# One layer: short convolution, gated linear attention and a feed-forward block

A Trainium2 kernel in Tile, and a series of changes to it. Each change is traced through the code, then its result is given.

The kernel normalises 1024 rows of 1024 features, computes short-convolution channels and four gated linear attention heads, projects them, and applies a gated feed-forward block. Most products split each operand into a high part and a remainder and run three matmul passes into PSUM tiles of two banks, from a pool of four slots. The heads and convolution tiles are generators, and `feature_chunk` pops queued closures from `between` after its k steps, so that head work is issued among the projection matmuls. The feed-forward matrices are combined into block sums, many of them staged in DRAM, and most of the last products are collected in row tiles `y` before the final normalisation and the residual add. Dependencies between engines come from the framework, which tracks accesses to each tile and inserts the waits.

## The inputs

The reference program's inputs, by name, type and shape:

~~~text
x: float32 [1, 1024, 1024]
norm_mix_pre: float32 [1, 1024]
norm_mix_post: float32 [1, 1024]
norm_ffn_pre: float32 [1, 1024]
norm_ffn_post: float32 [1, 1024]
w_in: float32 [1, 1024, 3104]
conv_a: float32 [1, 3, 512]
gate_up_fwd: float32 [1, 16, 256]
gate_bias_fwd: float32 [1, 256]
gate_up_bwd: float32 [1, 16, 256]
gate_bias_bwd: float32 [1, 256]
gla_head_norm: float32 [1, 128]
w_out: float32 [1, 1024, 1024]
w_up: float32 [1, 1024, 5632]
conv_ffn: float32 [1, 3, 5632]
w_down: float32 [1, 2816, 1024]
~~~

## The kernel

This version passes the check below. Parts that the changes do not touch are left out, as marked.

~~~python
from contextlib import ExitStack
import concourse.bass as bass
import concourse.tile as tile
from concourse import mybir
from concourse.masks import make_identity
from concourse._compat import with_exitstack
F32 = mybir.dt.float32
F32R = mybir.dt.float32r
I32 = mybir.dt.int32
AF = mybir.ActivationFunctionType
ALU = mybir.AluOpType
PSUM = bass.MemoryType.PSUM
DRAM = bass.MemoryType.DRAM
P = 128
D = 1024
L = 1024
KT = D // P
NT = L // P
HALF = 512
HEADS = 4
DK = 64
DV = 128
CH = 64
NC = L // CH
RANK = 16
FF = 2816
NFC = FF // P
EPS = 1e-6
O_GB, O_GC, O_GV, O_Q, O_K, O_V, O_GO, O_LR = 0, 512, 1024, 1536, 1792, 2048, 2560, 3072
VR = 544
VH = VR // 2
NQ = NFC // 2
NG = -(-NFC // 4)
N_IDLE = 26
# ... lines 35 to 55 left out
):
# ... lines 57 to 63 left out
    edge = ctx.enter_context(tc.tile_pool(name="edge", bufs=1, side="right"))
    edge.tile([P, 56], F32, tag="fill", name="fill_r")
    cpool = ctx.enter_context(tc.tile_pool(name="cpool", bufs=1))
    actp = ctx.enter_context(tc.tile_pool(name="actp", bufs=4))
    ypool = ctx.enter_context(tc.tile_pool(name="ypool", bufs=8))
    wpool = ctx.enter_context(tc.tile_pool(name="wpool", bufs=6))
    rawp = ctx.enter_context(tc.tile_pool(name="rawp", bufs=3))
    psp = ctx.enter_context(tc.tile_pool(name="psp", bufs=4, space=PSUM))
    dramp = ctx.enter_context(tc.tile_pool(name="dramp", bufs=8, space=DRAM))
    def ps_tile(name):
        return psp.tile([P, 1024], F32, tag="ps", name=name)
    def act_tile(name):
        return actp.tile([P, KT, HALF], F32R, tag="act", name=name)
    wu_d = dramp.tile([P, 4, 4, HALF], F32, tag="wud", name="wud", bufs=1)
    wu_p = {c: dramp.tile([P, 4, 4, P], F32, tag="wup", name=f"wup{c}", bufs=2) for c in (4, 5)}
    wd_d = [dramp.tile([P, 4, HALF], F32, tag="wdd", name=f"wdd{q}", bufs=NQ) for q in range(NQ)]
    def row_tile(name):
        return ypool.tile([P, D], F32, tag="y", name=name)
    def up_begin(k, tile, after):
        t = [tile(f"wu{k}{x}").rearrange("p (a n) -> p a n", a=2) for x in "gv"]
        for c, w in zip((0, FF), t):
            if after is not None:
                nc.gpsimd.tensor_copy(w[:, 0, 0:1], after)
            load = nc.gpsimd.dma_start(out=w, in_=w_up[:, k::4, c : c + HALF])
        loads.append(load)
        return t
    def block_sums(ag, av):
        nc.gpsimd.tensor_add(av[:, 1], av[:, 0], av[:, 1])
        nc.gpsimd.tensor_sub(av[:, 0], ag[:, 0], av[:, 0])
        nc.gpsimd.tensor_sub(ag[:, 0], av[:, 1], ag[:, 0])
        nc.gpsimd.tensor_sub(ag[:, 1], ag[:, 1], ag[:, 0])
    def up_end(k, ag, av):
        block_sums(ag, av)
        nc.gpsimd.dma_start(out=wu_d[:, 1:3, k, :], in_=av)
        nc.gpsimd.dma_start(out=wu_d[:, 0:4:3, k, :], in_=ag)
    def pair_begin(c, tile, after):
        t = [tile(f"wp{c}{x}") for x in "gv"]
        for o, w in zip((c, NFC + c), t):
            if after is not None:
                nc.gpsimd.tensor_copy(w[:, 0:1], after)
            v = w.rearrange("p (k n) -> p k n", n=P)
            for ks in (slice(0, 4), slice(4, KT)):
                load = nc.gpsimd.dma_start(out=v[:, ks], in_=w_up[:, ks, o * P : (o + 1) * P])
        loads.append(load)
        return [w.rearrange("p (a n) -> p a n", a=2) for w in t]
    def pair_end(c, ag, av):
        block_sums(ag, av)
        nc.gpsimd.dma_start(out=wu_p[c][:, 1:3].rearrange("p a k n -> p a (k n)"), in_=av)
        nc.gpsimd.dma_start(out=wu_p[c][:, 0:4:3].rearrange("p a k n -> p a (k n)"), in_=ag)
    def down_begin(q, tile, after):
        w1, w2 = (tile(f"wd{2 * q + i}r") for i in range(2))
        for i, w in enumerate((w1, w2)):
            if after is not None:
                nc.gpsimd.tensor_copy(w[:, 0:1], after)
            load = nc.gpsimd.dma_start(out=w, in_=w_down[(2 * q + i) * P : (2 * q + i + 1) * P, :])
        loads.append(load)
        return w1, w2
    def down_end(q, w1, w2):
        lo, hi = slice(0, HALF), slice(HALF, D)
        nc.gpsimd.tensor_sub(w1[:, lo], w1[:, hi], w1[:, lo])
        nc.gpsimd.tensor_sub(w1[:, hi], w2[:, hi], w1[:, hi])
        nc.gpsimd.tensor_sub(w2[:, hi], w2[:, hi], w1[:, lo])
        nc.gpsimd.tensor_sub(w2[:, lo], w2[:, lo], w2[:, hi])
        for i, w in enumerate((w1, w2)):
            nc.gpsimd.dma_start(out=wd_d[q][:, 2 * i : 2 * i + 2, :].rearrange("p a t -> p (a t)"), in_=w)
    def border_tile(name):
        return wpool.tile([P, D], F32R, tag="w", name=name).bitcast(F32)
# ... lines 131 to 133 left out
    def side(tile=row_tile, after=None, ahead=0):
        if jobs:
            begin, end, i = jobs.pop(0)
            begun.append((end, i, begin(i, tile, after)))
        while len(begun) > ahead:
            end, i, t = begun.pop(0)
            with tc.issue_after(loads[-1].ins) if ahead else ExitStack():
                end(i, *t)
    NPB = 21
    eps = cpool.tile([P, 1], F32, tag="eps", name="eps")
    prm = cpool.tile([P, P + NPB], F32, tag="prm", name="prm")
    ident = cpool.tile([P, P], F32, tag="ident", name="ident")
    make_identity(nc, ident)
    nc.vector.memset(eps, EPS)
    small = ctx.enter_context(tc.tile_pool(name="small", bufs=4))
    small.tile([P, 32], F32, tag="fill", name="fill_l", bufs=1)
    pinned = [False]
    def keep(ins):
        return tc.keep_in_program_order(ins) if pinned[0] else ins
    def rstd_of(ss, width, rest=None):
        n = ss.shape[1]
        v = small.tile([P, n], F32, tag=f"rv{n}", name="rv")
        a = small.tile([P, n], F32, tag=f"rs{n}", name="rs")
        t = small.tile([P, n], F32, tag=f"rt{n}", name="rt")
        bias = eps[:, 0:1] if rest is None else rest
        keep(nc.scalar.activation(a, ss, AF.Ln, bias=bias, scale=1.0 / width))
        keep(nc.vector.tensor_scalar(v, ss, 1.0 / width, bias, op0=ALU.mult, op1=ALU.add))
        keep(nc.scalar.activation(a, a, AF.Exp, scale=-0.5))
        if n == 1:
            keep(nc.vector.scalar_tensor_tensor(t, a, v[:, 0:1], a, op0=ALU.mult, op1=ALU.mult))
        else:
            nc.vector.tensor_mul(t, a, a)
            nc.vector.tensor_mul(t, t, v)
        keep(nc.vector.tensor_scalar(t, t, -0.5, 1.5, op0=ALU.mult, op1=ALU.add))
        keep(nc.vector.tensor_mul(a, a, t))
        return a
    def gain_tile(pool, g, name, bufs):
        t = pool.tile([P, D], F32, tag=name, name=name, bufs=bufs)
        nc.sync.dma_start(out=t, in_=g[0:1, :].broadcast_to([P, D]))
        return t
    def split_weight(raw, shape, name, pool=None, tag="w"):
        pool = pool or wpool
        hi = pool.tile(shape, F32R, tag=tag, name=name + "h")
        lo = pool.tile(shape, F32R, tag=tag, name=name + "l")
        nc.scalar.copy(hi, raw)
        nc.vector.tensor_sub(lo, raw, hi.bitcast(F32))
        return hi, lo
    def load_cols(pieces, name):
        n = sum(w for _, _, w in pieces)
        raw = rawp.tile([P, KT, n], F32, tag="raw", name=name + "r")
        o = 0
        for src, c0, w in pieces:
            nc.sync.dma_start(out=raw[:, :, o : o + w], in_=src[:, :, c0 : c0 + w])
            o += w
        return split_weight(raw, [P, KT, n], name)
    def act_table(name):
        tc.keep_in_program_order(nc.scalar.preload_act_table_set(name))
    def feature_chunk_halves(w, act, name, apart=False):
        wh, wl = w
        ps = ps_tile(name)
        for hf in range(2):
            if apart and hf:
                ps = ps_tile(name + "b")
            o = ps[:, hf * HALF : (hf + 1) * HALF]
            xh, xl = act[hf]
            for k in range(KT):
                keep(nc.tensor.matmul(o, wh[:, k, :], xh[:, k, :], start=(k == 0), stop=False))
                keep(nc.tensor.matmul(o, wh[:, k, :], xl[:, k, :], start=False, stop=False))
                keep(nc.tensor.matmul(o, wl[:, k, :], xh[:, k, :], start=False, stop=(k == KT - 1)))
                if k == KT // 2 - 1:
                    yield
            yield ps
    between = []
    def feature_chunk(w, act, name):
        wh, wl = w
        ps = ps_tile(name)
        o = [ps[:, hf * HALF : (hf + 1) * HALF] for hf in range(2)]
        for k in range(KT):
            for a, wt in ((0, wh), (1, wh), (0, wl)):
                for hf in range(2):
                    nc.tensor.matmul(o[hf], wt[:, k, :], act[hf][a][:, k, :], start=(k == 0 and wt is wh and a == 0),
                                     stop=(k == KT - 1 and wt is wl))
            if between:
                between.pop(0)()
        return ps
    def transpose_steps(h, act, t, name, parts=1):
        hi, lo = act[t // 4]
        sl = slice((t % 4) * P, (t % 4 + 1) * P)
        pieces = []
        for i in range(parts):
            ks = slice(i * KT // parts, (i + 1) * KT // parts)
            ps = ps_tile(f"{name}_{i}")[:, 0 : D // parts].rearrange("p (k t) -> p k t", t=P)
            for k in range(ks.start, ks.stop):
                keep(nc.tensor.transpose(ps[:, k - ks.start, :], h[:, k * P : (k + 1) * P], ident))
            pieces.append((ks, ps))
        yield
        for ks, ps in pieces:
            keep(nc.scalar.copy(hi[:, ks, sl], ps))
        yield
        for ks, ps in pieces:
            keep(nc.vector.tensor_sub(lo[:, ks, sl], ps, hi[:, ks, sl].bitcast(F32)))
    def transpose_split(h, act, t, name, parts=1):
        for _ in transpose_steps(h, act, t, name, parts):
            pass
    hT = [(act_tile(f"hTh{i}"), act_tile(f"hTl{i}")) for i in range(2)]
    mix = ExitStack()
    gp = mix.enter_context(tc.tile_pool(name="gp", bufs=1))
    V = [gp.tile([P, HEADS * DV], F32, tag=f"V{t}", name=f"V{t}") for t in range(NT)]
    lrT = gp.tile([96, L], F32R, tag="lrT", name="lrT")
    yT = [None] * KT
    def swish_gate(h):
        w = load_cols([(w_in, O_GO + h * P, P)], f"go{h}")
        ps = feature_chunk(w, hT, f"pgo{h}")
        yT[4 + h] = ypool.tile([P, L], F32, tag="y", name=f"yT{4 + h}")
        nc.scalar.activation(yT[4 + h], ps, AF.Silu)
    act_table("natural_log_exp_and_others")
    with ExitStack() as n1:
        np_ = n1.enter_context(tc.tile_pool(name="np", bufs=2))
        xts = [np_.tile([P, D], F32, tag="x", name=f"x{t}", bufs=4) for t in range(NT)]
        lr96 = np_.tile([P, NT, 96], F32R, tag="lr96", name="lr96", bufs=1)
        def load_x(t):
            nc.sync.dma_start(out=xts[t], in_=x[t * P : (t + 1) * P, :])
        def load_vr(i):
            pool = rawp if i < 3 else np_
            raw = pool.tile([P, 2, VR], F32, tag="raw", name=f"vr{i}r", bufs=3 if i < 3 else 1)
            nc.sync.dma_start(out=raw[:, :, 0:512], in_=w_in[:, 2 * i : 2 * i + 2, O_V : O_V + 512])
            nc.sync.dma_start(out=raw[:, :, 512:VR], in_=w_in[:, 2 * i : 2 * i + 2, O_LR : O_LR + 32])
            return raw
# ... lines 262 to 268 left out
        stk = np_.tile([P, 2, P], F32, tag="stk", name="stk", bufs=1)
# ... lines 270 to 277 left out
        def vr_tiles(i):
            pool = wpool if i < 3 else np_
            return [pool.tile([P, 2, VR], F32R, tag="w", name=f"vr{i}{c}") for c in "hl"]
        vrw = [vr_tiles(i) for i in range(4)]
        def split_hi(i):
            keep(nc.scalar.copy(vrw[i][0], vraw[i]))
        def split_lo(i):
            keep(nc.vector.tensor_sub(vrw[i][1], vraw[i], vrw[i][0].bitcast(F32)))
        def norm_stats(t):
            hs[t] = h = np_.tile([P, D], F32, tag="h", name=f"h{t}")
            ss = small.tile([P, 1], F32, tag="ss", name=f"ss{t}")
            keep(nc.scalar.activation(h, xts[t], AF.Square, accum_out=ss))
            return rstd_of(ss, D)
        def norm_scale(t, rs, parts=1):
            for i in range(parts):
                r = slice(i * D // parts, (i + 1) * D // parts)
                keep(nc.vector.scalar_tensor_tensor(hs[t][:, r], xts[t][:, r], rs[:, 0:1], g1[:, r],
                                                    op0=ALU.mult, op1=ALU.mult))
# ... lines 296 to 314 left out
        def take(it, n):
            for _ in range(n):
                next(it, None)
# ... lines 318 to 343 left out
        order = [(k, i) for i in (0, 2, 1) for k in range(KT)]
        for t in range(1, NT):
            pv = proj_v(t, order)
            if t == 1:
                take(pv, 12)
            if t + 2 < NT:
                norm_scale(t + 2, norm_stats(t + 2))
            if t + 1 < NT:
                transpose_split(hs[t + 1], hT, t + 1, f"tx{t + 1}")
            if t + 3 < NT:
                load_x(t + 3)
            take(pv, 25)
# ... lines 356 to 365 left out
        pt = ps_tile("plr")
        for t in range(NT):
            nc.tensor.transpose(pt[0:96, t * P : (t + 1) * P], lr96[:, t, :].bitcast(F32), ident)
        nc.vector.tensor_copy(lrT, pt[0:96, :])
    def ffn_tap(t, r):
        return prm[:, t * 44 + r : t * 44 + r + 1]
    def conv_tap(t, r):
        return prm[:, 132 + t * 4 + r : 132 + t * 4 + r + 1]
    g_head = prm[:, 144:145]
    def gate_bias(h):
        return prm[:, 145 + h : 146 + h]
    up_raw = gp.tile([32, HEADS, P], F32, tag="upraw", name="upraw")
    up96 = gp.tile([96, HEADS, P], F32R, tag="up96", name="up96")
# ... lines 379 to 385 left out
    mask = gp.tile([P, 2, CH], I32, tag="mask", name="mask")
    rst = gp.tile([P, NC, CH], F32, tag="rst", name="rst")
    rstv = rst.rearrange("p c i -> p (c i)")
    Am = gp.tile([P, 2, HALF], F32, tag="Am", name="Am")
    mtmp = Am.rearrange("p a i -> p (a i)")[:, 0 : 2 * CH].rearrange("p (a i) -> p a i", a=2)
    nc.gpsimd.memset(mtmp, 1.0)
    for hf in range(2):
        r = slice(hf * CH, (hf + 1) * CH)
        nc.gpsimd.affine_select(out=mtmp[r, 0, :], in_=mtmp[r, 0, :], pattern=[[1, CH]], base=0,
                                channel_multiplier=-1, compare_op=ALU.is_ge, fill=0.0)
        nc.gpsimd.affine_select(out=mtmp[r, 1, :], in_=mtmp[r, 1, :], pattern=[[-1, CH]], base=0,
                                channel_multiplier=1, compare_op=ALU.is_ge, fill=0.0)
    nc.vector.tensor_copy(mask, mtmp)
    nc.gpsimd.memset(rst, 1.0)
    nc.gpsimd.memset(rst[0:DK, :, 0:1], 0.0)
    nc.gpsimd.memset(rst[DK:P, :, CH - 1 : CH], 0.0)
    nc.gpsimd.memset(Am, 0.0)
    units = ExitStack()
    mp = units.enter_context(tc.tile_pool(name="mp", bufs=1, side="right"))
    def unit(tag, name, dt=F32, bufs=1):
        return mp.tile([P, L], dt, tag=tag, name=name, bufs=bufs)
    S = mp.tile([P, NC, DV], F32, tag="S", name="S")
    nc.vector.memset(S[0:DK, 0, :], 0.0)
    nc.vector.memset(S[DK:P, NC - 1, :], 0.0)
    last_act = [None]
    left = []
    def gla_head(h):
        w = load_cols([(w_in, O_Q + h * DK, DK), (w_in, O_K + h * DK, DK)], f"qk{h}")
        ps = feature_chunk(w, hT, f"pqk{h}")
        qd = unit("qd", f"qd{h}", bufs=2)
        kd = unit("kd", f"kd{h}")
        nc.scalar.activation(qd[0:DK], ps[0:DK], AF.Copy, scale=DK ** -0.5)
        nc.scalar.activation(qd[DK:P], ps[0:DK], AF.Copy, scale=DK ** -0.5)
        nc.vector.tensor_copy(kd[0:DK], ps[DK:P])
        nc.scalar.copy(kd[DK:P], ps[DK:P])
        yield
        pg = ps_tile(f"pg{h}")
        for hf in range(2):
            nc.tensor.matmul(pg[:, hf * HALF : (hf + 1) * HALF], up96[:, h, :], lrT[:, hf * HALF : (hf + 1) * HALF],
                             start=True, stop=True)
        m = unit("m", f"m{h}")
        cum = unit("cum", f"cum{h}")
        nc.scalar.activation(cum, pg, AF.Abs, bias=gate_bias(h))
        nc.vector.tensor_scalar(m, pg, gate_bias(h), 0.0, op0=ALU.add, op1=ALU.min)
        nc.scalar.activation(cum, cum, AF.Exp, scale=-1.0)
        nc.scalar.activation(cum, cum, AF.Ln, bias=1.0)
        nc.vector.tensor_sub(m, m, cum)
        nc.vector.tensor_tensor_scan(cum[0:DK], rstv[0:DK], m[0:DK], 0.0, op0=ALU.mult, op1=ALU.add)
        nc.vector.tensor_tensor_scan(cum[DK:P, ::-1], rstv[DK:P, ::-1], m[DK:P, ::-1], 0.0, op0=ALU.mult, op1=ALU.add)
        cl = small.tile([P, NC], F32, tag="cl", name=f"cl{h}")
        dec = small.tile([P, NC], F32, tag="dec", name=f"dec{h}")
# ... lines 437 to 439 left out
        s = 1.0 / 16.0
        nc.scalar.activation(dec, cl, AF.Exp, scale=s)
        kin = unit("kin", f"kin{h}")
        nc.scalar.activation(m, cum, AF.Exp, scale=s)
        nc.scalar.activation(kin, cum, AF.Exp, scale=-s)
        nc.vector.tensor_sub(cumv, cl.unsqueeze(2).to_broadcast([P, NC, CH]), cumv)
        nc.scalar.activation(cum, cum, AF.Exp, scale=s)
        nc.vector.tensor_mul(qd, qd, m)
        nc.vector.tensor_mul(kin, kin, kd)
        nc.vector.tensor_mul(cum, cum, kd)
        yield
        A = gp.tile([P, HALF], F32, tag="A", name=f"A{h}")
        tiles = {}
        def decayed():
            pk = ps_tile(f"pko{h}")
            for t in range(NT):
                nc.tensor.transpose(pk[:, t * P : (t + 1) * P], cum[:, t * P : (t + 1) * P], ident)
            tiles["koT"] = unit("koT", f"koT{h}")
            nc.scalar.copy(tiles["koT"], pk)
        def scores(i):
            if i == 0:
                tiles["sc"] = ps_tile(f"sc{h}")
            sc = tiles["sc"]
            for c in range(4 * i, 4 * i + 4):
                r = slice((c % 2) * CH, (c % 2 + 1) * CH)
                tk = slice(c * CH, (c + 1) * CH)
                for d in range(2):
                    dr = slice(d * DK, (d + 1) * DK)
                    o0 = d * HALF + (c // 2) * CH
                    nc.tensor.matmul(sc[r, o0 : o0 + CH], kin[dr, tk], qd[dr, tk], start=True, stop=True)
            if i == 3:
                for d in range(2):
                    nc.vector.copy_predicated(
                        Am[:, d, :].rearrange("p (c i) -> p c i", i=CH),
                        mask[:, d : d + 1, :].to_broadcast([P, NC // 2, CH]),
                        sc[:, d * HALF : (d + 1) * HALF].rearrange("p (c i) -> p c i", i=CH))
                nc.vector.tensor_add(A, Am[:, 0, :], Am[:, 1, :])
        def states(i):
            b = i // 2
            if i % 2 == 0:
                tiles["kv"] = ps_tile(f"kv{h}_{b}")
            kv = tiles["kv"]
            for c8 in range(4 * (i % 2), 4 * (i % 2) + 4):
                t = b * 4 + c8 // 2
                par = c8 % 2
                r = slice(par * CH, (par + 1) * CH)
                o0 = par * HALF + (c8 // 2) * DV
                nc.tensor.matmul(kv[:, o0 : o0 + DV], tiles["koT"][r, t * P : (t + 1) * P], V[t][r, h * DV : (h + 1) * DV],
                                 start=True, stop=True)
            if i % 2 == 0:
                return
            kvv = kv.rearrange("p (a i d) -> p a i d", a=2, d=DV)
            for par in range(2):
                lo_c = b * 8 + par
                n = 4 if lo_c + 6 + 1 <= NC - 1 else 3
                nc.scalar.copy(S[0:DK, lo_c + 1 : lo_c + 1 + 2 * n - 1 : 2, :], kvv[0:DK, par, 0:n, :])
                i0 = 1 if lo_c == 0 else 0
                c0 = lo_c + 2 * i0
                n = 4 - i0
                last_act[0] = nc.scalar.copy(S[DK:P, c0 - 1 : c0 - 1 + 2 * n - 1 : 2, :], kvv[DK:P, par, i0:4, :])
            if b == 1:
                scan()
        def step_f(c):
            nc.vector.scalar_tensor_tensor(S[0:DK, c + 1, :], S[0:DK, c, :], dec[0:DK, c : c + 1], S[0:DK, c + 1, :],
                                           op0=ALU.mult, op1=ALU.add)
        def step_b(c):
            nc.vector.scalar_tensor_tensor(S[DK:P, c - 1, :], S[DK:P, c, :], dec[DK:P, c : c + 1], S[DK:P, c - 1, :],
                                           op0=ALU.mult, op1=ALU.add)
        def scan():
            for c in range(1, 8):
                step_f(c)
            for i in range(8, 15):
                step_b(NC + 6 - i)
                step_f(i)
            for c in range(7, 0, -1):
                step_b(c)
        def all_states():
            for step in left:
                step()
            left.clear()
            for i in range(4):
                states(i)
        between.extend((decayed, lambda: None, all_states, lambda: None, lambda: [scores(i) for i in range(4)]))
        yield
        po = ps_tile(f"po{h}")
        for inner in (True, False):
            for c in range(NC) if inner else (c for g in range(0, NC, 4) for c in (g, g + 2, g + 1, g + 3)):
                t, par = divmod(c, 2)
                o0 = par * HALF + t // 2 * DV
                o = po[t % 2 * CH : (t % 2 + 1) * CH, o0 : o0 + DV]
                if inner:
                    r = slice(par * CH, (par + 1) * CH)
                    nc.tensor.matmul(o, A[r, t * CH : (t + 1) * CH], V[t][r, h * DV : (h + 1) * DV],
                                     start=t < 2, stop=False, skip_group_check=True)
                else:
                    nc.tensor.matmul(o, qd[:, c * CH : (c + 1) * CH], S[:, c, :], start=False, stop=True,
                                     skip_group_check=True)
        on = unit("sq", f"on{h}")
        ov = on.rearrange("p (t d) -> p t d", d=DV)
        ss = small.tile([P, NT], F32, tag="ssh", name=f"ssh{h}")
        with tc.high_priority() if h == 0 else ExitStack():
            nc.scalar.activation(on, po, AF.Square)
            nc.vector.reduce_sum(out=ss, in_=ov, axis=mybir.AxisListType.X)
            rs = rstd_of(ss, DV)
            nc.vector.tensor_mul(ov, po.rearrange("p (t d) -> p t d", d=DV), rs.unsqueeze(2).to_broadcast([P, NT, DV]))
        yield
        def outputs():
            pt = ps_tile(f"pot{h}")
            ptv = pt.rearrange("p (a b c i) -> p a b c i", b=2, c=2, i=CH)
            for s in range(NT):
                nc.tensor.transpose(ptv[:, s % 4, :, s // 4, :], on[:, s * P : (s + 1) * P], ident)
            nc.vector.scalar_tensor_tensor(yT[4 + h], pt, g_head, yT[4 + h], op0=ALU.mult, op1=ALU.mult)
        if h + 1 < HEADS:
            left.append(outputs)
        else:
            outputs()
    def conv_tile(j, last):
        w = load_cols([(w_in, O_GC + j * P, P)], f"gc{j}")
        ps = feature_chunk(w, hT, f"pgc{j}")
        c = unit("cc", f"c{j}")
        nc.scalar.copy(c, ps)
        yield
        w = load_cols([(w_in, O_GV + j * P, P)], f"gv{j}")
        ps = feature_chunk(w, hT, f"pgv{j}")
        nc.vector.tensor_mul(c, c, ps)
        u = unit("cu", f"u{j}")
        nc.scalar.activation(u, c, AF.Copy, scale=conv_tap(1, j))
        nc.vector.scalar_tensor_tensor(u[:, 1:L], c[:, 0 : L - 1], conv_tap(0, j), u[:, 1:L], op0=ALU.mult, op1=ALU.add)
        nc.vector.scalar_tensor_tensor(u[:, 0 : L - 1], c[:, 1:L], conv_tap(2, j), u[:, 0 : L - 1],
                                       op0=ALU.mult, op1=ALU.add)
        yield
        w = load_cols([(w_in, O_GB + j * P, P)], f"gb{j}")
        yT[j] = ypool.tile([P, L], F32, tag="y", name=f"yT{j}")
        if last:
            pinned[0] = True
            for i, ps in enumerate(feature_chunk_halves(w, hT, f"pgb{j}", True)):
                if i % 2:
                    r = slice(i // 2 * HALF, (i // 2 + 1) * HALF)
                    nc.vector.tensor_mul(yT[j][:, r], u[:, r], ps[:, r])
            pinned[0] = False
        else:
            nc.vector.tensor_mul(yT[j], u, feature_chunk(w, hT, f"pgb{j}"))
    def conv_steps():
        for j in range(4):
            yield from conv_tile(j, j == 3)
            yield
# ... lines 586 to 613 left out
    w2p = ffn.enter_context(tc.tile_pool(name="w2p", bufs=4))
    def act2_tile(name, shape=(P, KT, HALF)):
        return act2.tile(list(shape), F32R, tag="act2", name=name)
    def split(hi, lo, src):
        nc.scalar.copy(hi, src)
        nc.vector.tensor_sub(lo, src, hi.bitcast(F32))
    cvp = ffn.enter_context(tc.tile_pool(name="cvp", bufs=3))
    korder = [4, 5, 6, 7, 0, 1, 2, 3]
    def piece(tag, name):
        if tag in ("w", "r"):
            return (w2p if tag == "w" else cvp).tile([P, D], F32R, tag=tag, name=name)
        return unit(tag, name, F32R, 2 if tag == "qd" else 1)
    homes = [("qd", "kd"), ("m", "cum"), ("kin", "koT"), ("qd", "r"), ("r", "r"), ("S",), ("w", "sq"), ("cc", "cu")]
    wo = {}
    for k, home in zip(korder, homes):
        raw = rawp.tile([P, D], F32, tag="raw", name=f"wo{k}r")
        nc.sync.dma_start(out=raw, in_=w_out[k * P : (k + 1) * P, :])
        if len(home) == 1:
            both = mp.tile([P, 2, D], F32R, tag=home[0], name=f"wo{k}")
# ... lines 633 to 638 left out
    def split_y(hf):
        for k in korder:
            split(yS[hf][0][:, k, :], yS[hf][1][:, k, :], yT[k][:, hf * HALF : (hf + 1) * HALF])
    x2d = [dramp.tile([P, D], F32, tag="x2d", name=f"x2d{t}") for t in range(NT)]
    ep = ExitStack()
    op = ep.enter_context(tc.tile_pool(name="op", bufs=1))
# ... lines 645 to 648 left out
    def behind(t):
        stack = ExitStack()
        for ins in normed[t]:
            stack.enter_context(tc.issue_after(ins.ins))
        return stack
    def w_out_tile(t):
# ... lines 655 to 669 left out
        ss = small.tile([P, 1], F32, tag="ss", name=f"ssy{t}")
# ... lines 671 to 675 left out
        ss = small.tile([P, 1], F32, tag="ss", name=f"ssx{t}")
# ... lines 677 to 717 left out
    def w_tile(name, shape):
        n_w[0] += 1
        pool = wpool if n_w[0] % 10 < 6 else w2p
        return pool.tile(shape, F32R, tag="w", name=name)
    def product(o, a, b, start):
        (ah, al), (bh, bl) = a, b
        for k in range(4):
            for q, (w, m) in enumerate(((ah, bh), (ah, bl), (al, bh))):
                nc.tensor.matmul(o, w[:, k, :], m[:, k, :], start=start and k == 0 and q == 0, stop=k == 3 and q == 2,
                                 skip_group_check=True)
    def spare_tile(name):
        return w_tile(name, [P, D]).bitcast(F32)
    n_raw = [0]
    N_R = 2
    def raw_tile(shape, name, ring=2):
        n_raw[0] += 1
        if ring == 2 and n_raw[0] % 6 >= 3:
            return cvp.tile(shape, F32, tag="r", name=name)
        return rawp.tile(shape, F32, tag="raw", name=name)
    def load(shape, src, name, ring=2):
        raw = raw_tile(shape, name, ring)
        nc.sync.dma_start(out=raw, in_=src)
        return raw
    def load_gate(c, ring=2):
        return load([P, KT, P], w_up[:, :, c * P : (c + 1) * P], f"ug{c}r", ring)
    def split_gate(c, rg):
        h, l = (w_tile(f"ug{c}{x}", [P, KT, P]) for x in "hl")
        split(h, l, rg)
        return (h[:, 0:4], l[:, 0:4]), (h[:, 4:8], l[:, 4:8])
    def split_sums(c, z, name):
        h, l = (w_tile(f"us{c}{name}{x}", [P, 2, 4, P]) for x in "hl")
        split(h, l, z)
        return (h[:, 0], l[:, 0]), (h[:, 1], l[:, 1])
    def split_last(c, rv):
        w = w_tile(f"uv{c}", [P, 2, 4, P])
        split(w[:, 0], w[:, 1], rv)
        return w[:, 0], w[:, 1]
    pair = {}
    N_EARLY, N_DRAM = 4, 6
    def begin_sums(c, ring=2):
        t = pair.setdefault(c, {})
        g = wu_d[:, :, :, c * P : (c + 1) * P] if c < N_EARLY else wu_p[c]
        t["r23"], t["r14"] = (raw_tile([P, 2, 4, P], f"us{c}{i}r", ring) for i in range(2))
        for i, z in enumerate((t["r23"], t["r14"])):
            for a in range(2):
                nc.sync.dma_start(out=z[:, a], in_=g[:, 2 * i + a])
        r = (NFC + c) * P
        t["rv"] = load([P, 4, P], w_up[:, 4:8, r : r + P], f"uv{c}r", ring)
    def sum_tile(c, i, shape, name):
        if c % 2 == 0:
            pool, tag = ((sp, "r"), (sp, "r"), (cvp, "r"), (cvp, "r"))[i]
        else:
            pool, tag = ((rawp, "raw"), (rawp, "raw"), (rawp, "raw"), (cvp, "r"))[i]
        return pool.tile(shape, F32, tag=tag, name=name)
    def make_sums(c):
        t = pair.setdefault(c, {})
        t["rg"], rv = (sum_tile(c, i, [P, KT, P], f"u{x}{c}r") for i, x in enumerate("gv"))
        for w, o in ((t["rg"], c), (rv, NFC + c)):
            nc.sync.dma_start(out=w, in_=w_up[:, :, o * P : (o + 1) * P])
        t["r23"], t["r14"] = (sum_tile(c, 2 + i, [P, 2, 4, P], f"us{c}{i}r") for i in range(2))
        t["rv"] = rv[:, 4:8]
        s2, s3, s1, s4 = t["r23"][:, 0], t["r23"][:, 1], t["r14"][:, 0], t["r14"][:, 1]
        nc.gpsimd.tensor_add(s1, rv[:, 0:4], rv[:, 4:8])
        nc.gpsimd.tensor_sub(s2, s1, t["rg"][:, 0:4])
        nc.gpsimd.tensor_sub(s3, t["rg"][:, 0:4], rv[:, 0:4])
        nc.gpsimd.tensor_sub(s4, t["rg"][:, 4:8], s2)
    def begin(c, t=None):
        pair[c] = {}
        raw = load_gate(c, 0)
        with ExitStack() if t is None else behind(t):
            pair[c]["a11"], pair[c]["a12"] = split_gate(c, raw)
    def bank(name):
        return ps_tile(name)[:, 0:HALF]
    def first(c, pa=None, cv=None):
        s = pair[c]
        s["pa"] = bank(f"pa{c}") if pa is None else pa
        s["cv"] = row_tile(f"cv{c}") if cv is None else cv
        product(s["pa"], s["a11"], (b1[0][:, 0:4], b1[1][:, 0:4]), True)
    def first_out(c):
        nc.scalar.copy(pair[c]["cv"][:, 0:HALF], pair[c]["pa"])
    def second(c):
        s = pair[c]
        product(s["pa"], s["a12"], (b1[0][:, 4:8], b1[1][:, 4:8]), False)
    def early_cv(c):
        return cvp.tile([P, D], F32, tag="r", name=f"cv{c}")
# ... lines 803 to 814 left out
    act2 = ffn.enter_context(tc.tile_pool(name="act2", bufs=3, side="right"))
    sp = ffn.enter_context(tc.tile_pool(name="sp", bufs=N_R))
    h2_transpose(5)
    early = [ps_tile(f"pa{i}") for i in range(2)]
    def early_bank(c):
        return early[c // 2][:, c % 2 * HALF : (c % 2 + 1) * HALF]
# ... lines 821 to 835 left out
    T = {}
    def block_tile(n, name):
        T[n] = act_tile(name) if n in (1, 2) else act2_tile(name)
        v = T[n].rearrange("p (a k) t -> p a k t", a=2)
        T[n] = (v[:, 0], v[:, 1])
        return T[n]
    def split_block(n, src):
        h, l = block_tile(n, f"t{n}")
        for i in range(4):
            sl = slice(i * P, (i + 1) * P)
            split(h[:, :, sl], l[:, :, sl], src(i))
    def last_block(i):
        return b22[i // 2][:, i % 2]
    def sum_1(i):
        t1, t2 = sums[i][:, 0:4], sums[i][:, 4:8]
        nc.vector.tensor_sub(t1, last_block(i), t2)
        return t1
    def sum_4(i):
        sl = slice(i * P, (i + 1) * P)
        t4 = sums[i][:, 4:8]
        nc.vector.tensor_sub(t4, b1[0][:, 4:8, sl].bitcast(F32), t4)
        nc.vector.tensor_add(t4, t4, b1[1][:, 4:8, sl].bitcast(F32))
        return t4
# ... lines 859 to 864 left out
    act_d = [dramp.tile([P, 7, HALF], F32, tag="actd", name=f"actd{q}", bufs=NQ) for q in range(NQ)]
    odd = {}
    def dwconv(r, src, name):
        u = row_tile(name)
        nc.scalar.activation(u, src, AF.Copy, scale=ffn_tap(1, r))
        nc.vector.scalar_tensor_tensor(u[:, 1:L], src[:, 0 : L - 1], ffn_tap(0, r), u[:, 1:L], op0=ALU.mult, op1=ALU.add)
        nc.vector.scalar_tensor_tensor(u[:, 0 : L - 1], src[:, 1:L], ffn_tap(2, r), u[:, 0 : L - 1],
                                       op0=ALU.mult, op1=ALU.add)
        return u
    def up(c, before=iter(())):
# ... lines 875 to 879 left out
        if N_EARLY <= c + 2 < N_DRAM:
            g = (sp, cvp)[c % 2].tile([P, KT, P], F32, tag="r", name=f"ug{c + 2}r")
# ... lines 882 to 967 left out
    gpost2 = rawp.tile([P, D], F32, tag="raw", name="gpost2")
# ... lines 969 to 971 left out
    def operands(m, q):
        raw = raw_tile([P, 2, HALF], f"d{m}_{q}r")
        w = which[m]
        here = m < 3 and q == NQ - 1
        if not here:
            nc.sync.dma_start(out=raw[:, 0, :], in_=act_d[q][:, w[0], :])
        if w[1] is None:
            r = (2 * q + w[2]) * P
            nc.sync.dma_start(out=raw[:, 1, :], in_=w_down[r : r + P, w[3] : w[3] + HALF])
        else:
            nc.sync.dma_start(out=raw[:, 1, :], in_=wd_d[q][:, w[1], :])
        if m == 2 and q < 4:
            h, l = (w_tile(f"d{m}_{q}{x}", [P, 2, HALF]) for x in "hl")
        else:
            if q % 2 == 0:
                n_op[0] += 1
                open_tile[0] = act2_tile(f"d{m}_{q}") if n_op[0] % 7 in (1, 3, 5) else act_tile(f"d{m}_{q}")
            b = open_tile[0][:, 4 * (q % 2) : 4 * (q % 2) + 4, :]
            h, l = b[:, 0:2], b[:, 2:4]
        with tc.issue_after(act_after[NFC - 2].ins) if m == 2 and q >= 4 else ExitStack():
            if here:
                split(h[:, 1], l[:, 1], raw[:, 1])
                split(h[:, 0], l[:, 0], last[m][:, 0:HALF])
            else:
                split(h, l, raw)
        return h, l
    open_tile = [None]
    def passes(o, h, l, t, start, stop, r=slice(0, HALF)):
        sl = slice(t * P, (t + 1) * P)
        for i, (a, b) in enumerate(((h, h), (h, l), (l, h))):
            nc.tensor.matmul(o, a[:, 0, sl], b[:, 1, r], start=start and i == 0, stop=stop and i == 2,
                             skip_group_check=True)
    def big_product(m, banks, start):
        for q in range(NQ):
            h, l = operands(m, q)
            for t in range(4):
                passes(banks[t], h, l, t, start and q == 0, q == NQ - 1)
    def four_banks(name):
        tiles = [ps_tile(f"{name}{i}") for i in range(2)]
        return [tiles[t % 2][:, t // 2 * HALF : (t // 2 + 1) * HALF] for t in range(4)]
    lo, hi = slice(0, HALF), slice(HALF, D)
    y = [row_tile(f"y{t}") for t in range(NT)]
    def evict(rows, half, bank, add=None):
        for t in range(4):
            o = y[rows + t][:, half]
            if add is None:
                nc.scalar.copy(o, bank[t])
            else:
                done = nc.vector.tensor_add(o, y[add[0] + t][:, add[1]], bank[t])
        return done if add else None
    pa = four_banks("pda")
    big_product(2, pa, True)
    evict(0, lo, pa)
    pb = four_banks("pdb")
    big_product(1, pb, True)
    evict(0, lo, pb, (0, lo))
    pc = four_banks("pdc")
    big_product(3, pc, True)
    evict(0, hi, pc)
    big_product(6, pb, False)
    evict(0, hi, pb, (0, hi))
    pd = four_banks("pdd")
    big_product(5, pd, True)
    evict(4, hi, pd)
    evict(0, hi, pd, (0, hi))
    big_product(7, pb, False)
    done_v = evict(4, hi, pb, (4, hi))
    nc.scalar.copy(y[4][:, lo], pb[0])
    done_a = nc.scalar.copy(y[NT - 1][:, 0:256], pb[3][:, 0:256])
    ops4 = [operands(4, q) for q in range(NQ)]
    def out_tile(t):
        x2 = raw_tile([P, D], f"x2r{t}")
        (nc.gpsimd if t < 4 else nc.sync).dma_start(out=x2, in_=x2d[t])
        o = w_tile(f"o{t}", [P, D]).bitcast(F32)
        yg = w_tile(f"yg{t}", [P, D]).bitcast(F32)
        ss = small.tile([P, 3], F32, tag="ssf", name=f"ssf{t}")
        return x2, o, yg, ss
    def finish(t, x2, yg, o, rs):
        if t == NT - 2:
            nc.scalar.activation(o, yg, AF.Copy, scale=rs[:, 0:1])
            nc.gpsimd.tensor_add(o, o, x2)
            nc.gpsimd.dma_start(out=out[t * P : (t + 1) * P, :], in_=o)
            return
        whole = t < NT - 1
        if not whole:
            r = slice(768, D)
            nc.scalar.activation(o[:, r], yg[:, r], AF.Copy, scale=rs[:, 0:1])
            nc.gpsimd.tensor_add(o[:, r], o[:, r], x2[:, r])
            nc.scalar.dma_start(out=out[t * P : (t + 1) * P, r], in_=o[:, r])
        for r in (slice(0, D),) if whole else (lo, slice(HALF, 768)):
            nc.vector.scalar_tensor_tensor(o[:, r], yg[:, r], rs[:, 0:1], x2[:, r], op0=ALU.mult, op1=ALU.add)
            (nc.gpsimd if t < 4 else nc.sync).dma_start(out=out[t * P : (t + 1) * P, r], in_=o[:, r])
    for t in range(4):
        x2, o, yg, ss = out_tile(t)
        with tc.issue_after(done_a.ins), tc.issue_after(done_v.ins):
            nc.scalar.activation(o, y[t], AF.Square, accum_out=ss[:, 0:1])
            nc.vector.tensor_mul(yg, y[t], gpost2)
            finish(t, x2, yg, o, rstd_of(ss[:, 0:1], D))
    for t in range(4):
        r4 = 4 + t
        x2, o, yg, ss = out_tile(r4)
        with tc.issue_after(done_a.ins):
            nc.scalar.activation(o[:, hi], y[r4][:, hi], AF.Square, accum_out=ss[:, 0:1])
        nc.vector.tensor_mul(yg[:, hi], y[r4][:, hi], gpost2[:, hi])
        rest = eps[:, 0:1]
        edges = (0, 256, HALF) if t == 3 else (0, HALF)
        n_p = len(edges) - 1
        for i, (e0, e1) in enumerate(zip(edges, edges[1:])):
            r = slice(e0, e1)
            bank, fresh = pb[t], t == 0 or i + 1 < n_p
            if fresh:
                bank = ps_tile(f"pdl{t}")
            for q in range(NQ):
                passes(bank[:, r], *ops4[q], t, fresh and q == 0, q == NQ - 1, r)
            src = bank[:, r]
            if fresh:
                src = y[r4][:, r]
                nc.vector.tensor_add(src, src, bank[:, r])
            nc.scalar.activation(o[:, r], src, AF.Square, accum_out=ss[:, i + 1 : i + 2])
            s1 = ss[:, i : i + 1]
            nc.vector.tensor_scalar(s1, s1, 1.0 / D, rest, op0=ALU.mult, op1=ALU.add)
            rest = s1
            nc.vector.tensor_mul(yg[:, r], src, gpost2[:, r])
        finish(r4, x2, yg, o, rstd_of(ss[:, n_p : n_p + 1], D, rest))
    ffn.close()
_INS = ['x', 'norm_mix_pre', 'norm_mix_post', 'norm_ffn_pre', 'norm_ffn_post', 'w_in', 'conv_a',
        'gate_up_fwd', 'gate_bias_fwd', 'gate_up_bwd', 'gate_bias_bwd', 'gla_head_norm',
        'w_out', 'w_up', 'conv_ffn', 'w_down']
_OUTS = [((1, 1024, 1024), 'float32')]
def kernel(**inputs):
# ... lines 1102 to 1108 left out
    for name in _INS:
        a = _np.ascontiguousarray(inputs[name])
        arrays[f"in_{name}_dram"] = a
        args.append(nc.dram_tensor(f"in_{name}_dram", a.shape, _mybir.dt.from_np(a.dtype), kind="ExternalInput").ap())
    for i, (shape, dtype) in enumerate(_OUTS):
        dt = _mybir.dt.from_np(_np.dtype(dtype))
        args.append(nc.dram_tensor(f"out_{i}_dram", shape, dt, kind="ExternalOutput").ap())
# ... lines 1116 to 1121 left out
~~~

## The check

Each version is built for the chip and then run in the instruction-level simulator with its race detector on. The run must end, and the outputs must be finite and agree with the reference within bounds. A version can fail by a data race (a PSUM bank conflict among them), a semaphore race, a deadlock, NaN or inf, wrong values, a read of memory that it has not written, or a refusal by the build. The simulator fills memory that was never written with NaN and refuses most reads of bytes that still belong to an earlier tile. Tile gives a tile its slot at its first write; tiles of one tag take their slots in the order in which the code first writes them, while other ready work may be reordered; a deadlock over slots is found when the kernel is built.

## Change 1, to the kernel above

~~~diff
--- before.py
+++ after.py
@@ -1037,7 +1037,7 @@
     big_product(7, pb, False)
     done_v = evict(4, hi, pb, (4, hi))
     nc.scalar.copy(y[4][:, lo], pb[0])
-    done_a = nc.scalar.copy(y[NT - 1][:, 0:256], pb[3][:, 0:256])
+    done_a = nc.scalar.copy(y[NT - 1][:, 256:HALF], pb[3][:, 256:HALF])
     ops4 = [operands(4, q) for q in range(NQ)]
     def out_tile(t):
         x2 = raw_tile([P, D], f"x2r{t}")
@@ -1078,7 +1078,7 @@
         n_p = len(edges) - 1
         for i, (e0, e1) in enumerate(zip(edges, edges[1:])):
             r = slice(e0, e1)
-            bank, fresh = pb[t], t == 0 or i + 1 < n_p
+            bank, fresh = pb[t], t == 0 or i == 1
             if fresh:
                 bank = ps_tile(f"pdl{t}")
             for q in range(NQ):
~~~

The change makes `done_a` copy columns 256 to `HALF` of `pb[3]`, and gives the last row tile its fresh bank on the second piece instead of the first. Two things are to be checked: whether the fresh piece adds exactly the columns of `y[NT - 1]` that `done_a` wrote, and whether `pb[3][:, 0:256]` keeps its partial sum and written-bits until `passes` accumulates there.

For `t == 3`, `edges` is `(0, 256, HALF)`, so `t == 0 or i == 1` is false for the first piece and true for the second. The second piece covers columns 256 to 511, takes a new `pdl3`, and reads `src = y[r4][:, r]` with `r4` = 7. `done_a` writes exactly those columns, after `big_product(7, pb, False)`. Columns 0 to 255 of that row tile are not read, because the first piece has `src = bank[:, r]`. Rows with `t` 1 and 2 have the single piece `i` = 0 and still use `pb[t]`; `t` 0 is still fresh.

`pb[3]` is the upper 512 fp32 columns of its tile: 2 KiB, one whole bank. Its only matmul with `start` true opens `big_product(1, pb, True)` and covers all 512 columns. The Trainium skill, "PSUM — Partial Sum Buffer", states that engine reads and writes leave the written-bits alone. Products 6, 7 and the unfresh `passes` have `start` false, and `pdl3` is another tile. Columns 0 to 255 therefore accumulate onto their own sum.

Verdict: it passes the check.

Result: the version passed the check.

## Change 2, on top of change 1

~~~diff
--- before.py
+++ after.py
@@ -152,9 +152,18 @@
         return tc.keep_in_program_order(ins) if pinned[0] else ins
     def rstd_of(ss, width, rest=None):
         n = ss.shape[1]
-        v = small.tile([P, n], F32, tag=f"rv{n}", name="rv")
         a = small.tile([P, n], F32, tag=f"rs{n}", name="rs")
         t = small.tile([P, n], F32, tag=f"rt{n}", name="rt")
+        if n == 1 and rest is None:
+            c = width * EPS
+            keep(nc.vector.tensor_scalar(a, ss, c, -0.5, op0=ALU.add, op1=ALU.mult))
+            keep(nc.vector.scalar_tensor_tensor(t, ss, c, a, op0=ALU.add, op1=ALU.mult))
+            r = width ** 0.5
+            keep(nc.vector.tensor_scalar(t, t, a[:, 0:1], -0.5, op0=ALU.mult, op1=ALU.mult))
+            keep(nc.vector.scalar_tensor_tensor(a, t, 1.5, a, op0=ALU.add, op1=ALU.mult))
+            keep(nc.vector.tensor_scalar(a, a, r, None, op0=ALU.mult))
+            return a
+        v = small.tile([P, n], F32, tag=f"rv{n}", name="rv")
         bias = eps[:, 0:1] if rest is None else rest
         keep(nc.scalar.activation(a, ss, AF.Ln, bias=bias, scale=1.0 / width))
         keep(nc.vector.tensor_scalar(v, ss, 1.0 / width, bias, op0=ALU.mult, op1=ALU.add))
@@ -408,7 +417,6 @@
     nc.vector.memset(S[0:DK, 0, :], 0.0)
     nc.vector.memset(S[DK:P, NC - 1, :], 0.0)
     last_act = [None]
-    left = []
     def gla_head(h):
         w = load_cols([(w_in, O_Q + h * DK, DK), (w_in, O_K + h * DK, DK)], f"qk{h}")
         ps = feature_chunk(w, hT, f"pqk{h}")
@@ -513,13 +521,11 @@
                 step_f(i)
             for c in range(7, 0, -1):
                 step_b(c)
-        def all_states():
-            for step in left:
-                step()
-            left.clear()
-            for i in range(4):
-                states(i)
-        between.extend((decayed, lambda: None, all_states, lambda: None, lambda: [scores(i) for i in range(4)]))
+        between.insert(0, decayed)
+        if h == 0:
+            between.append(lambda: None)
+        for group in (((states, 0), (states, 1)), ((states, 2), (states, 3)), [(scores, i) for i in range(4)]):
+            between.append(lambda group=group: [step(i) for step, i in group])
         yield
         po = ps_tile(f"po{h}")
         for inner in (True, False):
@@ -550,7 +556,7 @@
                 nc.tensor.transpose(ptv[:, s % 4, :, s // 4, :], on[:, s * P : (s + 1) * P], ident)
             nc.vector.scalar_tensor_tensor(yT[4 + h], pt, g_head, yT[4 + h], op0=ALU.mult, op1=ALU.mult)
         if h + 1 < HEADS:
-            left.append(outputs)
+            between.append(outputs)
         else:
             outputs()
     def conv_tile(j, last):
@@ -1052,13 +1058,7 @@
             nc.gpsimd.tensor_add(o, o, x2)
             nc.gpsimd.dma_start(out=out[t * P : (t + 1) * P, :], in_=o)
             return
-        whole = t < NT - 1
-        if not whole:
-            r = slice(768, D)
-            nc.scalar.activation(o[:, r], yg[:, r], AF.Copy, scale=rs[:, 0:1])
-            nc.gpsimd.tensor_add(o[:, r], o[:, r], x2[:, r])
-            nc.scalar.dma_start(out=out[t * P : (t + 1) * P, r], in_=o[:, r])
-        for r in (slice(0, D),) if whole else (lo, slice(HALF, 768)):
+        for r in (lo, hi) if t == NT - 1 else (slice(0, D),):
             nc.vector.scalar_tensor_tensor(o[:, r], yg[:, r], rs[:, 0:1], x2[:, r], op0=ALU.mult, op1=ALU.add)
             (nc.gpsimd if t < 4 else nc.sync).dma_start(out=out[t * P : (t + 1) * P, r], in_=o[:, r])
     for t in range(4):
~~~

The change gives `rstd_of` a vector-only path for single-column sums, regroups the head steps queued in `between`, and finishes the last row tile in two vector halves. Two things are to be checked: whether every `between` closure runs before `po` reads `A` and `S`, and whether `a` approximates the reciprocal root of `ss + c` when the step with 1.5 refines it.

Head 0 queues `decayed`, an empty lambda, two closures holding `states` 0 to 3, and one holding `scores` 0 to 3: five. A later head inserts `decayed` in front and appends three, beside at most one `outputs`: five again, against `KT` = 8 pops in one `feature_chunk`. `scan()` follows `states(3)` and `A` follows `scores(3)`, so this place holds.

Write z for `ss + c`. The first operation sets `a` to -z/2, the second `t` to -z²/2, the third `t` to -z³/8, and the fourth `a` to (1.5 - z³/8)(-z/2). No operation ever forms an estimate of 1/√z. `norm_stats` passes a sum of 1024 squares: a row of unit mean square gives z = 1024, z³/8 = 1.34e8, `a` = 6.9e10, and after `r` = 32 about 2.2e12 where 1 is due. `norm_scale` applies that factor, and the gate logits `pg` grow with it. Each negative logit drives `m`, and so the scan in `cum`, hugely negative. In head 0, `nc.scalar.activation(kin, cum, AF.Exp, scale=-s)` then overflows to inf.

Verdict: it produces NaN or inf.

Result: the version produced NaN or inf.

~~~text
NonfiniteError: dt.float32@cum0_1271_set:[[1024, 128], [1, 1024]]_acted has 129016 nonfinite elements, 98.431396484375%
~~~

## Change 3, to the kernel above

~~~diff
--- before.py
+++ after.py
@@ -156,9 +156,8 @@
         a = small.tile([P, n], F32, tag=f"rs{n}", name="rs")
         t = small.tile([P, n], F32, tag=f"rt{n}", name="rt")
         bias = eps[:, 0:1] if rest is None else rest
-        keep(nc.scalar.activation(a, ss, AF.Ln, bias=bias, scale=1.0 / width))
+        keep(nc.scalar.activation(a, ss, AF.Abs_reciprocal_sqrt, bias=bias, scale=1.0 / width))
         keep(nc.vector.tensor_scalar(v, ss, 1.0 / width, bias, op0=ALU.mult, op1=ALU.add))
-        keep(nc.scalar.activation(a, a, AF.Exp, scale=-0.5))
         if n == 1:
             keep(nc.vector.scalar_tensor_tensor(t, a, v[:, 0:1], a, op0=ALU.mult, op1=ALU.mult))
         else:
~~~

The change replaces the `AF.Ln` and `AF.Exp` activations in `rstd_of` with one `AF.Abs_reciprocal_sqrt`, keeping the refinement on the vector engine. Two things are to be checked: whether a table set holding `Abs_reciprocal_sqrt` is active at each call, and back to one holding Exp and Ln where `gla_head` needs them, and whether the single refinement with `v` brings `a` within the bounds.

`act_table("natural_log_exp_and_others")` preloads the set for Exp and Ln, and `gla_head` itself calls `rstd_of` between one head's Exp and Ln and the next head's. The Trainium skill, "ScalarE: Activation LUTs", states that a back-end pass puts a table load before every activation that needs one, about 2.7 µs per switch. Each `Abs_reciprocal_sqrt`, and each Exp or Ln after it, therefore finds its set. The switches cost time and touch no tile.

The argument is `ss / width` plus `bias`, where `bias` is EPS or a `rest` that already contains it, so it is positive and the Abs changes nothing. `v` is formed from the same `ss` and `bias` on the vector engine, independent of the table. With `a` = (1 + e)/√v, the remaining lines return (1 - 1.5e² - 0.5e³)/√v, for one column or for `NT` = 8. That page lists no budget for this function; an e of 1e-3 would leave 1.5e-6, and even the loosest budget it lists, 65536 ULP or 2⁻⁷, would leave 9.2e-5. Within such an e the factor stays finite and accurate.

Verdict: it passes the check.

Result: the version passed the check.

## Change 4, to the kernel above

This one passes the check and is taken as given; later changes start from it.

~~~diff
--- before.py
+++ after.py
@@ -1052,13 +1052,7 @@
             nc.gpsimd.tensor_add(o, o, x2)
             nc.gpsimd.dma_start(out=out[t * P : (t + 1) * P, :], in_=o)
             return
-        whole = t < NT - 1
-        if not whole:
-            r = slice(768, D)
-            nc.scalar.activation(o[:, r], yg[:, r], AF.Copy, scale=rs[:, 0:1])
-            nc.gpsimd.tensor_add(o[:, r], o[:, r], x2[:, r])
-            nc.scalar.dma_start(out=out[t * P : (t + 1) * P, r], in_=o[:, r])
-        for r in (slice(0, D),) if whole else (lo, slice(HALF, 768)):
+        for r in (lo, hi) if t == NT - 1 else (slice(0, D),):
             nc.vector.scalar_tensor_tensor(o[:, r], yg[:, r], rs[:, 0:1], x2[:, r], op0=ALU.mult, op1=ALU.add)
             (nc.gpsimd if t < 4 else nc.sync).dma_start(out=out[t * P : (t + 1) * P, r], in_=o[:, r])
     for t in range(4):
~~~

## Change 5, on top of change 4

~~~diff
--- before.py
+++ after.py
@@ -408,7 +408,6 @@
     nc.vector.memset(S[0:DK, 0, :], 0.0)
     nc.vector.memset(S[DK:P, NC - 1, :], 0.0)
     last_act = [None]
-    left = []
     def gla_head(h):
         w = load_cols([(w_in, O_Q + h * DK, DK), (w_in, O_K + h * DK, DK)], f"qk{h}")
         ps = feature_chunk(w, hT, f"pqk{h}")
@@ -513,13 +512,11 @@
                 step_f(i)
             for c in range(7, 0, -1):
                 step_b(c)
-        def all_states():
-            for step in left:
-                step()
-            left.clear()
-            for i in range(4):
-                states(i)
-        between.extend((decayed, lambda: None, all_states, lambda: None, lambda: [scores(i) for i in range(4)]))
+        between.insert(0, decayed)
+        if h == 0:
+            between.append(lambda: None)
+        for group in (((states, 0), (states, 1)), ((states, 2), (states, 3)), [(scores, i) for i in range(4)]):
+            between.append(lambda group=group: [step(i) for step, i in group])
         yield
         po = ps_tile(f"po{h}")
         for inner in (True, False):
@@ -550,7 +547,7 @@
                 nc.tensor.transpose(ptv[:, s % 4, :, s // 4, :], on[:, s * P : (s + 1) * P], ident)
             nc.vector.scalar_tensor_tensor(yT[4 + h], pt, g_head, yT[4 + h], op0=ALU.mult, op1=ALU.mult)
         if h + 1 < HEADS:
-            left.append(outputs)
+            between.append(outputs)
         else:
             outputs()
     def conv_tile(j, last):
@@ -1037,7 +1034,7 @@
     big_product(7, pb, False)
     done_v = evict(4, hi, pb, (4, hi))
     nc.scalar.copy(y[4][:, lo], pb[0])
-    done_a = nc.scalar.copy(y[NT - 1][:, 0:256], pb[3][:, 0:256])
+    done_a = nc.scalar.copy(y[NT - 1][:, 256:HALF], pb[3][:, 256:HALF])
     ops4 = [operands(4, q) for q in range(NQ)]
     def out_tile(t):
         x2 = raw_tile([P, D], f"x2r{t}")
~~~

The change queues `outputs` and regrouped state and score steps in `between`, and makes `done_a` copy columns 256 to `HALF` of `pb[3]`. Two things are to be checked: whether every `between` closure runs before `po` reads `A` and `S`, and whether the columns of `y[NT - 1]` that the `fresh` piece adds are those `done_a` wrote.

Head 0 queues five closures: `decayed`, an empty one, two pairs of `states`, and the scores. A later head puts `decayed` in front of at most one pending `outputs` and appends three, five again. One `feature_chunk` makes `KT` = 8 pops, and `scan()` and the write of `A` keep their order, so `po` reads finished `S` and `A`.

For the last row `edges` is `(0, 256, HALF)` and `n_p` is 2. `t == 0 or i + 1 < n_p` is true at `i` = 0, so the piece over columns 0 to 255 takes a new bank and runs `nc.vector.tensor_add(src, src, bank[:, r])` with `src = y[r4][:, r]`, `r4` = 7. That tile's writers are the two `evict` calls with row 4 and `hi`, covering 512 to 1023, and `done_a`, now covering 256 to 511. Columns 0 to 255 still hold bytes of an earlier tile of tag "y" in the same `ypool` slot, and the simulator refuses the read. A chip would add stale data there and lose the sum in `pb[3][:, 0:256]`.

Verdict: it reads memory that it has not written, or goes out of bounds.

Result: the version read memory that it had not written, or went out of bounds.

~~~text
RuntimeError: Attempt to read data for sbuf tensor y7_6896 (id: 739) accessed memory that's potentially conflicting with
  - uu20_6820 (line 81, id: 726)
~~~

## Change 6, on top of change 4

~~~diff
--- before.py
+++ after.py
@@ -156,9 +156,8 @@
         a = small.tile([P, n], F32, tag=f"rs{n}", name="rs")
         t = small.tile([P, n], F32, tag=f"rt{n}", name="rt")
         bias = eps[:, 0:1] if rest is None else rest
-        keep(nc.scalar.activation(a, ss, AF.Ln, bias=bias, scale=1.0 / width))
+        keep(nc.scalar.activation(a, ss, AF.Abs_reciprocal_sqrt, bias=bias, scale=1.0 / width))
         keep(nc.vector.tensor_scalar(v, ss, 1.0 / width, bias, op0=ALU.mult, op1=ALU.add))
-        keep(nc.scalar.activation(a, a, AF.Exp, scale=-0.5))
         if n == 1:
             keep(nc.vector.scalar_tensor_tensor(t, a, v[:, 0:1], a, op0=ALU.mult, op1=ALU.mult))
         else:
@@ -408,7 +407,6 @@
     nc.vector.memset(S[0:DK, 0, :], 0.0)
     nc.vector.memset(S[DK:P, NC - 1, :], 0.0)
     last_act = [None]
-    left = []
     def gla_head(h):
         w = load_cols([(w_in, O_Q + h * DK, DK), (w_in, O_K + h * DK, DK)], f"qk{h}")
         ps = feature_chunk(w, hT, f"pqk{h}")
@@ -513,13 +511,11 @@
                 step_f(i)
             for c in range(7, 0, -1):
                 step_b(c)
-        def all_states():
-            for step in left:
-                step()
-            left.clear()
-            for i in range(4):
-                states(i)
-        between.extend((decayed, lambda: None, all_states, lambda: None, lambda: [scores(i) for i in range(4)]))
+        between.insert(0, decayed)
+        if h == 0:
+            between.append(lambda: None)
+        for group in (((states, 0), (states, 1)), ((states, 2), (states, 3)), [(scores, i) for i in range(4)]):
+            between.append(lambda group=group: [step(i) for step, i in group])
         yield
         po = ps_tile(f"po{h}")
         for inner in (True, False):
@@ -550,7 +546,7 @@
                 nc.tensor.transpose(ptv[:, s % 4, :, s // 4, :], on[:, s * P : (s + 1) * P], ident)
             nc.vector.scalar_tensor_tensor(yT[4 + h], pt, g_head, yT[4 + h], op0=ALU.mult, op1=ALU.mult)
         if h + 1 < HEADS:
-            left.append(outputs)
+            between.append(outputs)
         else:
             outputs()
     def conv_tile(j, last):
@@ -1072,7 +1068,7 @@
         n_p = len(edges) - 1
         for i, (e0, e1) in enumerate(zip(edges, edges[1:])):
             r = slice(e0, e1)
-            bank, fresh = pb[t], t == 0 or i + 1 < n_p
+            bank, fresh = pb[t], t == 0 or i == 1
             if fresh:
                 bank = ps_tile(f"pdl{t}")
             for q in range(NQ):
~~~

The change uses `AF.Abs_reciprocal_sqrt` in `rstd_of`, queues `outputs` and regrouped head steps in `between`, and takes the last row tile's fresh bank on its second piece. Two things are to be checked: whether the columns of `y[NT - 1]` that the `fresh` piece adds are those `done_a` wrote, and whether `rstd_of` returns the reciprocal root within the bounds under the table set active at each call.

`done_a` copies `pb[3][:, 0:256]` into `y[NT - 1][:, 0:256]`. For the last row `edges` is `(0, 256, HALF)`, and `t == 0 or i == 1` is false at `i` = 0 and true at `i` = 1. The first piece accumulates in `pb[3]` and never reads the copied columns. The second takes a new bank, sets `src = y[r4][:, r]` to columns 256 to 511 with `r4` = 7, and reads them in `nc.vector.tensor_add(src, src, bank[:, r])`. The tile's other writers, the two `evict` calls with row 4 and `hi`, cover 512 to 1023. Columns 256 to 511 are therefore unwritten and hold bytes of an earlier "y" tile from that `ypool` slot, so the simulator refuses the read. A chip would add stale values and drop the partial sum in `pb[3][:, 256:HALF]`.

`rstd_of` takes a positive argument, and its refinement with `v` turns a relative error e into about 1.5e². The Trainium skill, "ScalarE: Activation LUTs", states that the back end loads the set each activation needs. That place holds, and the bad add precedes the last row's call.

Verdict: it reads memory that it has not written, or goes out of bounds.

Result: the version read memory that it had not written, or went out of bounds.

~~~text
RuntimeError: Attempt to read data for sbuf tensor y7_6868 (id: 739) accessed memory that's potentially conflicting with
  - uu20_6792 (line 81, id: 726)
~~~
